# A change to a kernel

A Trainium2 kernel in raw Bass. Each change is traced through the code before it is run; then its result is given, and at the end why.

## The inputs

From the reference program:

~~~python
D_MODEL = 2048
BATCH = 1
SEQ = 256
DEPTH = 1
MLA_HEADS = 8
QK_NOPE = 128
QK_ROPE = 64
V_HEAD = 128
Q_LORA = 512
KV_LORA = 512
ROPE_THETA = 10000.0
SWA_Q_HEADS = 16
SWA_KV_HEADS = 2
SWA_GROUP = SWA_Q_HEADS // SWA_KV_HEADS
SWA_HEAD_DIM = 64
WINDOW = 128
BLOCK = 128
REL_BUCKETS = 32
REL_MAX_DIST = 128
MLP_HIDDEN = 4 * D_MODEL
EPS = 1e-6
MLA_WIDTH = MLA_HEADS * V_HEAD
SWA_WIDTH = SWA_Q_HEADS * SWA_HEAD_DIM
MIX_WIDTH = MLA_WIDTH + SWA_WIDTH
SWA_KV_WIDTH = SWA_KV_HEADS * SWA_HEAD_DIM
IN_WIDTH = Q_LORA + KV_LORA + QK_ROPE + SWA_WIDTH + 2 * SWA_KV_WIDTH
IN_SPLIT_POINTS = (
    Q_LORA,
    Q_LORA + KV_LORA,
    Q_LORA + KV_LORA + QK_ROPE,
    Q_LORA + KV_LORA + QK_ROPE + SWA_WIDTH,
    Q_LORA + KV_LORA + QK_ROPE + SWA_WIDTH + SWA_KV_WIDTH,
)
SGU_WIDTH = D_MODEL // 2
SGU_CHUNK = 128
SGU_GROUPS = 8
SGU_GROUP_DIM = SGU_WIDTH // SGU_GROUPS
HY_WIDTH = D_MODEL // 2
HY_ORDER = 2
HY_SHORT = 3
HY_EMB = 33
HY_BANDS = (HY_EMB - 1) // 2
def setup_inputs(seed=0):
    out = dict(first_inputs(seed))
    for name, value in second_inputs(seed + 1).items():
        if name != "x":
            out[name + "_2"] = value
    return out
def setup_inputs(seed=0):
    import zlib
    import numpy as np
    out = dict(_drawn_inputs(seed))
    spreads = {}
    factors = {'attn_norm': 3.325,
     'q_a_norm': 8.0,
     'kv_a_norm': 6.016,
     'sinks': 8.0,
     'b_ada_2': 8.0,
     'b_in_2': 8.0,
     'sgu_ln_g_2': 192.368,
     'sgu_ln_b_2': 200.0,
     'sgu_b_2': 200.0,
     'hy_conv_w_2': 2.876,
     'hy_conv_b_2': 8.0,
     'hy_w1_2': 7.767,
     'hy_b1_2': 8.0,
     'hy_w2_2': 6.526,
     'hy_b2_2': 8.0,
     'hy_freq_2': 8.0,
     'hy_w3_2': 5.813,
     'hy_skip_2': 2.994,
     'w_branch_b_2': 2.927,
     'b_o_2': 200.0,
     'ln1_b_2': 2.831,
     'b_m1_2': 8.0,
     'b_m2_2': 8.0,
     'ln2_b_2': 2.749,
     'sgu_w_2': 3.071}
    for name, (base, spread) in spreads.items():
        noise = np.random.default_rng([zlib.crc32(name.encode()), seed]).standard_normal(out[name].shape)
        drawn = base * np.exp(spread * noise) if base else spread * noise
        out[name] = __import__('jax').numpy.asarray(drawn.astype(out[name].dtype))
    for name, factor in factors.items():
        out[name] = (out[name] * factor).astype(out[name].dtype)
    return out
~~~

## The kernel

This version passes the check below. Parts that the changes do not touch are left out, as marked.

~~~python
import math
from contextlib import ExitStack
import concourse.bass as bass
import numpy as np
from concourse import mybir
F32 = mybir.dt.float32
F32R = mybir.dt.float32r
I32 = mybir.dt.int32
BF16 = mybir.dt.bfloat16
ALU = mybir.AluOpType
ACT = mybir.ActivationFunctionType
AX = mybir.AxisListType
P = 128
D = 2048
S = 256
NB = S // P
DC = D // P
# ... lines 18 to 23 left out
SWH = 16
# ... lines 25 to 30 left out
HYC = 24
# ... lines 32 to 35 left out
TILE = 2048
RING = 5
HIGH = 3
T_IN, T_KR, T_QB, T_KVB, T_WOUT = 0, 18, 19, 22, 26
T_MLP1 = 42
T_Z = 170
T_BA, T_BB, T_WO, T_MLP2 = 242, 250, 258, 274
SWA_0, MLA_0 = 9, T_WOUT
LAST = (T_Z - 1, T_MLP2 - 1, 401)
# ... lines 45 to 56 left out
U_IN, U_QB, U_KVB, U_WOUT, U_MLP1, U_Z = 0, 10, 16, 24, 32, 80
U_BA, U_BB, U_WO, U_MLP2, U_END = 116, 124, 132, 136, 184
# ... lines 59 to 63 left out
def stream_order():
    order, a = [("w", w) for w in range(T_MLP1 + 2)], 0
# ... lines 66 to 80 left out
ORDER = stream_order()
# ... lines 82 to 85 left out
    slot, use, held_by = [], [], []
    for n, (kind, i) in enumerate(ORDER):
# ... lines 88 to 96 left out
SLOT, USE, HELD_BY = slots()
def place(w):
    return WHERE["w", w]
def job(w):
# ... lines 101 to 104 left out
    if w < T_WOUT:
        return "pair", U_QB + 2 * (w - T_QB), 0
# ... lines 107 to 112 stand in the diff
    if T_BA <= w < T_BB:
        return "column", U_BA + w - T_BA, 0
    if T_BB <= w < T_WO:
        return "half", U_BA + w - T_BA, 0
    if T_WO <= w < T_MLP2:
        return "tok", U_WO + (w - T_WO) // 4, 4 * ((w - T_WO) % 4)
    t0, u0 = (T_MLP1, U_MLP1) if w < T_Z else (T_MLP2, U_MLP2)
    q, l = divmod(w - t0, QT)
# ... lines 121 to 125 left out
def begins(w):
    kind, u, k0 = job(w)
    return kind in ("column", "half", "pair", "narrow") or k0 == 0 or T_WOUT <= w < T_MLP1 and k0 == 8
def ends(w):
    kind, u, k0 = job(w)
    if T_WOUT <= w < T_MLP1:
        return k0 in (4, 12)
    return kind in ("column", "half", "pair", "narrow") or k0 == (12 if kind == "tok" else 8)
# ... lines 134 to 160 left out
def _program(nc, dram, out, ctx):
    names = {}
    def sem(name):
        if name not in names:
            names[name] = ctx.enter_context(nc.semaphore(name))
        return names[name]
# ... lines 167 to 172 left out
    w_lo = at("w_lo", [P, RING, TILE], F32R, 0)
    w_hi = at("w_hi", [P, HIGH, TILE], F32R, 40 * K)
    xs = at("xs", [P, DC, 2 * S], F32R, 64 * K)
    out_t = at("out_t", [P, DC, S], F32, 64 * K)
    resid = at("resid", [P, NB, D], F32, 96 * K)
# ... lines 178 to 185 left out
    ident = at("ident", [P, P], F32, o)
    ones = at("ones", [P, P], F32, o + 512)
    mod = at("mod", [P, 96], F32, o + 1024)
# ... lines 189 to 218 left out
    bias = at("bias", [P, SWH, 3 * P], F32, Z)
# ... lines 220 to 257 left out
    turned = at("turned", [P, 2, 4, S], F32, Z)
# ... lines 259 to 300 left out
    ps = ctx.enter_context(nc.psum_tensor("ps", [P, 8, 512], F32))
# ... lines 302 to 305 left out
    def f(ap):
        return ap.bitcast(F32)
# ... lines 308 to 310 left out
    cross_ready, squared, act_hi = sem("cross_ready"), sem("squared"), sem("act_hi")
    psum_free = [sem(f"psum_free_{i}") for i in range(2)]
# ... lines 313 to 319 stand in the diff
    def summed(e, u, w):
        if T_QB <= w < T_WOUT and u % 2 == 0:
# ... lines 322 to 328 stand in the diff
        return ps[:, 2 * (u % 2), :].rearrange("p (c s) -> p c s", c=2)
    def conv_bank(c):
        return ps[:, 4 + c // 2, (c % 2) * S:(c % 2) * S + S]
    def turned_bank(b):
        return ps[:, b:b + 2, :].rearrange("p b (h s) -> p (b h) s", h=2)
    def block(n):
        return slice(512 * n, 512 * n + 512)
    blk = ctx.enter_context(nc.Block())
    @blk.sync
    def _(sp):
        ws = dram["wstream"]
        def load(n):
            m = columns_of(ORDER[n][1]) if ORDER[n][0] == "w" else TILE
            sp.dma_start(stage[:, SLOT[n], 0:m], ws[n][:, 0:m]).then_inc(loaded[SLOT[n]], 16)
# ... lines 343 to 350 left out
        for t in range(NB):
            sp.dma_start(resid[:, t, :], dram["x"][:, t, :]).then_inc(sem("tokens_loaded"), 16)
        load(4)
        for n in range(RING, len(ORDER)):
            kind, k = ORDER[HELD_BY[n]]
# ... lines 356 to 366 left out
    def _(pool):
# ... lines 368 to 371 left out
        pool.dma_start(ident[:], dram["ident"]).then_inc(sem("consts_loaded"), 16)
# ... lines 373 to 387 left out
        def load_w3(i):
            n, half = divmod(i, 2)
# ... lines 390 to 404 left out
        pool.wait_ge(sem("seam_turned"), since("f", "turned") + 4)
# ... lines 406 to 446 left out
    def _(pe):
        def weights_moved(w, rhs, k0, nj, u, off, first, last, ready):
            for j in range(nj):
                k = k0 + j
                if ready is not None and j % 4 == 0:
                    pe.wait_ge(*ready(k // 4))
                for c in range(2):
                    a = off + (j * 2 + c) * P
                    o2 = acc(u)[:, c]
                    hi, lo = w_hi[:, w % HIGH, a:a + P], w_lo[:, SLOT[place(w)], a:a + P]
# ... lines 457 to 460 left out
        def narrow(w, rhs, u):
            for k in range(DC):
                o2 = acc(u)[0:ROPE, 0]
                a = slice(k * ROPE, k * ROPE + ROPE)
                hi, lo = w_hi[:, w % HIGH, a], w_lo[:, SLOT[place(w)], a]
# ... lines 466 to 469 left out
        def both_halves(w, rhs, k0, nj, u, first, last, ready, hook):
            for j in range(nj):
# ... lines 472 to 474 left out
                if ready is not None and j % 2 == 0:
                    pe.wait_ge(*ready(k // 2))
                end = last and j == nj - 1
                out = [ps[:, 2 * (u % 2) + c, :] for c in range(2)]
                hi = [w_hi[:, w % HIGH, (j * 2 + c) * P:(j * 2 + c) * P + P] for c in range(2)]
                lo = [w_lo[:, SLOT[place(w)], (j * 2 + c) * P:(j * 2 + c) * P + P] for c in range(2)]
                if end:
                    for c in range(2):
                        pe.matmul(out[c][:, S:2 * S], lo[c], rhs[:, k, 0:S], start=False, stop=False)
                for c in range(2):
                    mm = pe.matmul(out[c], hi[c], rhs[:, k, :], start=(first and j == 0), stop=end)
                if not end:
# ... lines 487 to 492 stand in the diff
                    k = k0 + j
                    a = j * 512
                    hi, lo = w_hi[:, w % HIGH, a:a + 512], w_lo[:, SLOT[place(w)], a:a + 512]
                    o2 = ps[:, 2 * (u % 2) + t, :]
                    x_hi, x_lo = rhs[:, k, t * P:t * P + P], rhs[:, k, S + t * P:S + t * P + P]
                    pe.matmul(o2, x_hi, hi, start=False, stop=False)
                    pe.matmul(o2, x_lo, hi, start=False, stop=False)
                    mm = pe.matmul(o2, x_hi, lo, start=False, stop=(j == 3))
# ... lines 501 to 503 left out
        def tokens_moved(w, rhs, k0, u, first, last):
            for j in range(4):
                k = k0 + j
                a = j * 512
                hi, lo = w_hi[:, w % HIGH, a:a + 512], w_lo[:, SLOT[place(w)], a:a + 512]
# ... lines 509 to 515 left out
        def column_by_column(w, rhs, u):
            for c in range(2):
                for k in range(SGUC):
                    a = (k * 2 + c) * P
                    o2 = one_bank(u)[:, c]
                    hi, lo = w_hi[:, w % HIGH, a:a + P], w_lo[:, SLOT[place(w)], a:a + P]
# ... lines 522 to 525 left out
        def tile(w, rhs, ready=None, hook=None):
            kind, u, k0 = job(w)
            first = begins(w)
            pe.wait_ge(lo_ready, w + 1)
            if first and u >= 2:
                pe.wait_ge(psum_free[u % 2], u // 2)
            if kind == "pair":
                weights_moved(w, rhs, 0, 4, u, 0, True, True, ready).then_inc(sem("half_done"), 1)
                if hook is not None:
                    hook()
# ... lines 536 to 541 stand in the diff
                mm = tokens_apart(w, rhs, k0, u) if w in LAST else tokens_moved(w, rhs, k0, u, first, ends(w))
            elif kind == "narrow":
                mm = narrow(w, rhs, u)
            elif kind == "column":
                mm = column_by_column(w, rhs, u)
            elif kind in ("up", "cross"):
                mm = both_halves(w, rhs, k0, 8, u, first, ends(w), ready, hook)
            else:
                if hook is not None:
                    weights_moved(w, rhs, k0, 4, u, 0, first, False, ready)
                    hook()
                    mm = weights_moved(w, rhs, k0 + 4, 4, u, 1024, False, ends(w), ready)
                else:
                    mm = weights_moved(w, rhs, k0, 8, u, 0, first, ends(w), ready)
            mm.then_inc(tile_done, 1)
        def stats(src, n, first, last, bank=4):
# ... lines 558 to 572 left out
        def turn_block(n, bank, first=None):
            for t in range(NB):
                if first is not None:
                    pe.wait_ge(first[0], first[1] + t + 1)
                for c in range(4):
                    a = 512 * n + P * c
                    mm = pe.transpose(ps[:, bank + c // 2, (c % 2) * S + t * P:(c % 2) * S + t * P + P],
                                      resid[:, t, a:a + P], ident[:])
            return mm
# ... lines 582 to 775 left out
                    mm.then_inc(sem("spectrum_made"), 1)
        def mlp(t0, u0, rhs_ready, hook=None, after=None):
# ... lines 778 to 787 stand in the diff
                    tile(w, hs, lambda g: (evac_done, u0 + QU * q + 2 * (g + 1)))
                else:
                    tile(w, hs)
                if t0 == T_MLP1:
                    filter_work(w - T_MLP1)
                if w == T_MLP2 + 2 * QT + 20:
                    pe.wait_ge(sem("gate_column"), 1)
                    turn_gate(80).then_inc(sem("gate_turned"), 1)
        mlp(T_MLP1, U_MLP1, lambda h: (sem("m_lo"), h // 2 + 1), after=lambda: m_turn(3))
        def turn_normed(name, n):
            if n == 1:
# ... lines 799 to 807 stand in the diff
                pe.wait_ge(sem("mixed_taken"), 1)
            else:
# ... lines 810 to 812 left out
            else:
                pe.wait_ge(evac_done, U_Z + 10 + 2 * half)
# ... lines 815 to 828 left out
        def back(i):
            pe.wait_ge(sem("y_made"), i + 1)
            for c in range(4):
                for j in range(2):
                    for m in range(2):
# ... lines 834 to 847 stand in the diff
                stats(sq[:, 1], 1, True, True, bank=4 + j).then_inc(sem("v_summed"), 1)
            if w in (T_Z + 19, T_Z + 21):
# ... lines 850 to 874 left out
        def turn_gate(c0):
            return pe.transpose(ps[0:DC, 6, 0:P], mod[:, c0:c0 + DC], ident[:])
# ... lines 877 to 881 left out
        pe.wait_ge(sem("yb_split"), 2)
        for w in range(T_BB, T_WO):
# ... lines 884 to 892 stand in the diff
                pe.wait_ge(sem("seam_normed"), since("ln2", "normed") + 4)
            elif n:
                pe.wait_ge(sem("seam_scaled"), since("ln2", "scaled") + n)
            turn_block(n, (4, 6, 0, 2)[n], (sem("seam_normed"), since("ln2", "normed")) if n == 0 else None).then_inc(sem("seam_turned"), 1)
    @blk.scalar
    def _(act):
        def split(w):
            n = place(w)
            act.wait_ge(loaded[SLOT[n]], 16 * USE[n])
            if w >= HIGH:
                act.wait_ge(tile_done, w - HIGH + 1)
            m = columns_of(w)
            act.activation(w_hi[:, w % HIGH, 0:m], stage[:, SLOT[n], 0:m], ACT.Copy).then_inc(hi_ready, 1)
# ... lines 906 to 919 left out
            act.activation(vb[:], va[:], ACT.Sqrt).then_inc(sem("root_ready"), 1)
        def token_root():
# ... lines 922 to 928 stand in the diff
            src = turned_bank(TURN[n])
            for i in (2, 3):
                k = 4 * n + i
# ... lines 932 to 947 stand in the diff
                a = resid[:, t, block(n)]
                if name == "f":
                    ins = act.activation(a, a, ACT.Copy, scale=r_tok[:, t:t + 1])
# ... lines 951 to 963 stand in the diff
        act.wait_ge(sem("cols_loaded"), 16)
        for g in range(4):
            act.wait_ge(sem(f"x_loaded_{g}"), 16)
            for i in range(4 * g, 4 * g + 4):
                act.activation(xin[:, i, 0:S], xraw[:, i, S:2 * S], ACT.Copy, scale=col("attn_norm", i)).then_inc(
# ... lines 969 to 979 left out
        def take_turned(b):
# ... lines 981 to 983 left out
            act.activation(prob_t[:, 0:4], ps[:, 6, :].rearrange("p (a b) -> p a b", b=P), ACT.Copy).then_inc(
                sem("probs_t_ready"), 1)
            act.activation(prob_t[:, 4:6], ps[:, 7, 0:2 * P].rearrange("p (a b) -> p a b", b=P), ACT.Copy).then_inc(
                sem("probs_t_ready"), 1)
        def latent(i):
# ... lines 989 to 992 left out
            for c in range(LC):
                act.activation((c_q, c_kv)[i][:, c, 0:S], c_raw[:, 4 * i + c, :], ACT.Copy,
                               scale=col(("q_a_norm", "kv_a_norm")[i], c)).then_inc(sem("c_hi"), 1)
# ... lines 996 to 1067 left out
        def head_hi(h):
            act.wait_ge(sem("head_valued"), h + 1)
            act.activation(xin[:, NH + h, 0:S], ps[:, 7, 0:S], ACT.Copy).then_inc(sem("head_hi"), 1)
        def m_hi(n):
            act.wait_ge(sem("m_turned"), n + 1)
            src = turned_bank(4 + 2 * (n % 2))
# ... lines 1074 to 1093 left out
        def take_up(u, w):
# ... lines 1095 to 1099 left out
                act.wait_ge(sem("block_squared"), 4)
            act.activation(tev[:, u % 2], ps[:, b:b + 2, S:2 * S], ACT.Copy).then_inc(cross_ready, 1)
            j = i % UPU
# ... lines 1103 to 1110 stand in the diff
            a = w - T_MLP1
            if a == 18:
                act.wait_ge(sem("hid_arg"), 1)
                act.activation(hid[0:64, :], hid_a[0:64, :], ACT.Sin).then_inc(sem("hid_sin"), 1)
            if a == 21:
# ... lines 1116 to 1118 left out
                act.activation(hid_k[:], hid[:], ACT.Copy).then_inc(sem("hid_hi"), 1)
            for i in range(4):
                if w == filter_tile(i) - 4:
                    act.wait_ge(sem("w3_loaded"), 64 * (i + 1))
                    act.activation(w3_hi[:], w3[:], ACT.Copy).then_inc(sem("w3_high"), 1)
            if a == 22:
                act.wait_ge(sem("delta_loaded"), 16)
                for j in range(NB):
                    act.activation(win[:, :, j, :], delta[:], ACT.Exp, scale=col("negt", j)).then_inc(
                        sem("win_ready"), 1)
            for i in range(4):
                if w == filter_tile(i) + 6:
# ... lines 1131 to 1133 left out
                    act.activation(k_made[:, 1:4:2], ps[:, 5:8:2, :], ACT.Copy).then_inc(sem("odd_taken"), 1)
            kind, u, _ = job(w)
            if kind == "up" and ends(w):
                take_up(u, w)
            n = u - U_Z + 4
            if n > 0 and job(w - 1)[1] == u - 1:
                square_block(n - 1, U_Z)
# ... lines 1141 to 1147 stand in the diff
                dst, fn = z_v[:, 2 * i:2 * i + 2, :], ACT.Gelu
            elif i < 8:
                dst, fn = z_u[:, 2 * i - 8:2 * i - 6, :], ACT.Gelu
            elif i < 28:
# ... lines 1152 to 1154 left out
            act.wait_ge(psum_free[u % 2], u // 2 + 1)
# ... lines 1156 to 1160 left out
        def middle_tap(u):
            act.wait_ge(psum_free[u % 2], u // 2 + 1)
            for c in range(2):
                k = 2 * (u - U_Z - 8) + c
                ins = act.activation(z_h[:, k, :], tev[:, u % 2, c], ACT.Identity, bias=col("conv_b", k),
                                     scale=col("conv_w", HYC + k))
            ins.then_inc(sem("middle_done"), 1)
        def take_input(i):
# ... lines 1169 to 1173 left out
            act.activation(u_tok[:], ps[:, 6:8, :], ACT.Copy).then_inc(sem("u_ready"), 1)
        def take_odd(i):
# ... lines 1176 to 1180 left out
            act.activation(v_spec[:, 1:4:2], ps[:, 5:8:2, :], ACT.Copy).then_inc(sem("odd_taken"), 1)
        act.wait_ge(sem("spectrum_stored"), 64)
        for w in range(T_Z, T_BA):
            split(w + 2)
            kind, u, _ = job(w)
# ... lines 1186 to 1201 left out
            if ends(w):
# ... lines 1203 to 1205 left out
                if 8 <= i < 20:
                    for c in range(2):
                        ins = act.activation(tev[:, u % 2, c], ps[:, b + c, S:2 * S], ACT.Identity,
                                             bias=col("b_in", 2 * i + c))
# ... lines 1210 to 1214 left out
            if w == T_Z + 17:
                act.wait_ge(sem("v_centered"), 2)
                for g in range(SGUC):
                    ins = act.activation(z_v[:, g, :], z_v[:, g, :], ACT.Identity, bias=col("sgu_b", g),
                                         scale=col("sgu_g", g))
                ins.then_inc(sem("v_normed"), 1)
            if w in (T_Z + 19, T_Z + 21):
                j = (w - T_Z - 19) // 2
                act.wait_ge(sem("vn_turned"), j + 1)
                act.activation(vn_tok[:, j].rearrange("p (a b) -> p a b", a=2), ps[:, 6:8, :], ACT.Copy).then_inc(
                    sem("vn_taken"), 1)
            if w == T_Z + 29:
                act.wait_ge(sem("gated"), 1)
                act.activation(y_a[:, :, 0:S], z_v[:], ACT.Copy).then_inc(sem("ya_hi"), 1)
        def take_yb(half):
            act.wait_ge(sem("conv_out"), 3 + half)
            act.wait_ge(tile_done, T_BA)
            act.activation(y_b[:, 4 * half:4 * half + 4, 0:S], z_h[:, 4 * half:4 * half + 4, :],
                           ACT.Copy).then_inc(sem("yb_hi"), 1)
        def take_gate(i):
# ... lines 1235 to 1237 left out
            act.activation(gate_t[:], ps[0:DC, 6, 0:P], ACT.Copy).then_inc(sem("gate_taken"), 1)
# ... lines 1239 to 1246 left out
        def mix_hi(u):
            act.wait_ge(sem("mix_ready"), u - U_BB + 1)
            c = 2 * (u - U_BB)
            act.activation(mixs[:, c:c + 2, 0:S], tev[:, u % 2], ACT.Copy).then_inc(sem("mix_hi"), 1)
        for w in range(T_BB, T_WO):
            split(w + 2)
# ... lines 1253 to 1264 stand in the diff
            kind, u, _ = job(w)
            if kind == "up" and ends(w):
                take_up(u, w)
            if w == T_MLP2 + 2 * QT + 21:
                take_gate(1)
        token_root()
        act.wait_ge(sem("seam_scaled"), since("ln2", "scaled") + 1)
        scale_block("ln2", 2)
        scale_block("ln2", 3)
        for n in range(4):
            act.wait_ge(sem("seam_turned"), since("ln2", "turned") + n + 1)
            src = turned_bank((4, 6, 0, 2)[n])
            for i in (2, 3):
                k = 4 * n + i
                ins = act.activation(out_t[:, k, :], src[:, i, :], ACT.Identity, bias=col("ln2_b", k),
                                     scale=col("ln2_g", k))
# ... lines 1281 to 1286 left out
    def _(dve):
        done = [0]
        def link(ins):
            ins.then_inc(sem("vec_step"), 1)
            done[0] += 1
            dve.wait_ge(sem("vec_step"), done[0])
        tt, ts, stt = dve.tensor_tensor, dve.tensor_scalar, dve.scalar_tensor_tensor
        def split(w):
            slot = SLOT[place(w)]
            dve.wait_ge(hi_ready, w + 1)
            m = columns_of(w)
            tt(w_lo[:, slot, 0:m], stage[:, slot, 0:m], f(w_hi[:, w % HIGH, 0:m]), ALU.subtract).then_inc(lo_ready, 1)
# ... lines 1299 to 1395 left out
        def chunk_steps(ch):
            part, half = divmod(ch, 2)
# ... lines 1398 to 1404 left out
        def take_bias(ch):
            dve.wait_ge(sem("bias_summed"), ch + 1)
            src = ps[:, 4 + 2 * (ch % 2):6 + 2 * (ch % 2), :].rearrange("p b (k g h) -> p h g (b k)", k=8, g=4)
# ... lines 1408 to 1525 left out
        def m_lo(n):
            dve.wait_ge(sem("m_hi"), n + 1)
            src = turned_bank(4 + 2 * (n % 2))
# ... lines 1529 to 1556 left out
        def condition(w):
            n = place(w) + 1
            kind, a = ORDER[n] if n < len(ORDER) else ("w", 0)
            if kind == "a":
                dve.wait_ge(loaded[SLOT[n]], 16 * USE[n])
                src = stage[:, SLOT[n], :]
                stt(src, src, 1.0, cond[:], ALU.mult, ALU.mult, accum_out=mod[:, a:a + 1]).then_inc(ada_mac, 1)
        def take_up(u, second):
# ... lines 1565 to 1574 left out
                took(tt(t, main, t, ALU.add), u)
            stt(t, t, 0.0, t, ALU.max, ALU.mult).then_inc(squared, 1)
            dve.wait_ge(act_hi, i + 1)
# ... lines 1578 to 1586 stand in the diff
                dve.wait_ge(sem("block_squared"), 4)
                link(dve.tensor_reduce(sum_[:], sums[:], AX.X, ALU.add))
                link(ts(var[:], sum_[:], 1.0 / D, EPS, ALU.mult, ALU.add))
# ... lines 1590 to 1597 left out
            if a == 22:
                dve.wait_ge(sem("hid_hi"), 1)
                tt(hid_k[64:P, :], hid[64:P, :], f(hid_k[64:P, :]), ALU.subtract).then_inc(sem("hid_split"), 1)
            for i in range(4):
                if w == filter_tile(i) - 3:
                    dve.wait_ge(sem("w3_high"), i + 1)
                    tt(w3_lo[:], w3[0:64], f(w3_hi[0:64]), ALU.subtract).then_inc(sem("w3_split"), 1)
# ... lines 1605 to 1611 left out
                if w == filter_tile(i) + 6:
                    dve.wait_ge(sem("odd_taken"), i + 1)
                    link(tt(k_made[:, 0:4:2], ps[:, 4:8:2, :], k_made[:, 1:4:2], ALU.add))
                    tt(k_made[:, 1:4:2], ps[:, 4:8:2, :], k_made[:, 1:4:2], ALU.subtract).then_inc(
# ... lines 1616 to 1618 left out
                if w == filter_tile(i) + 3:
                    tt(h_sd[:, 1], filt[:, 0], filt[:, 1], ALU.subtract).then_inc(sem("filters_added"), 1)
# ... lines 1621 to 1625 left out
            kind, u, _ = job(w)
# ... lines 1627 to 1642 left out
        def normed(name, n):
            for t in range(NB):
                a = resid[:, t, block(n)]
                if name == "f":
                    ins = ts(a, a, r_tok[:, t:t + 1], None, ALU.mult)
                else:
                    ins = ts(a, a, mean_var[:, t, 0:1], r_tok[:, t:t + 1], ALU.subtract, ALU.mult)
                ins.then_inc(sem("seam_normed"), 1)
# ... lines 1651 to 1666 stand in the diff
            for i in range(2):
                k = 4 * n + i
# ... lines 1669 to 1683 stand in the diff
        dve.wait_ge(sem("block_squared"), 8)
# ... lines 1685 to 1691 stand in the diff
            tt(v_spec[:, 1:4:2], ps[:, 4:8:2, :], v_spec[:, 1:4:2], ALU.subtract).then_inc(sem("u_taken"), 1)
            dve.wait_ge(sem("u_taken"), i + 1)
        def real_part(i):
# ... lines 1695 to 1697 left out
            link(tt(y_spec[:, 0:2], y_spec[:, 0:2], y_spec[:, 2:4], ALU.subtract))
# ... lines 1699 to 1702 left out
        def even_odd(i):
            tt(v_spec[:, 0:2], y_spec[:, 0:4:2], y_spec[:, 1:4:2], ALU.add)
            tt(v_spec[:, 2:4], y_spec[:, 0:4:2], y_spec[:, 1:4:2], ALU.subtract).then_inc(sem("y_made"), 1)
            dve.wait_ge(sem("y_made"), i + 1)
        def skip_add(i):
            n, half = divmod(i, 2)
# ... lines 1709 to 1716 left out
        def gate(i):
            n, half = divmod(i, 2)
            dve.wait_ge(evac_done, U_Z + 14 + 4 * n + 2 * half)
# ... lines 1720 to 1814 left out
        def mix_lo(u):
            c = 2 * (u - U_BB)
            dve.wait_ge(sem("mix_hi"), u - U_BB + 1)
            tt(mixs[:, c:c + 2, S:2 * S], tev[:, u % 2], f(mixs[:, c:c + 2, 0:S]), ALU.subtract).then_inc(evac_done, 1)
# ... lines 1819 to 1832 left out
        def last_block(u, row, i):
            for t in range(NB):
                if t == 0:
                    dve.wait_ge(sem("half_done"), 7 + i)
                else:
                    dve.wait_ge(tile_done, LAST[i - 1] + 1)
# ... lines 1839 to 1849 left out
                else:
                    ins.then_inc(evac_done, 1)
# ... lines 1852 to 1860 stand in the diff
            if w == T_WO + 6:
                second_scale()
            _, u, k0 = job(w)
            n = u - U_WO
            b = block(n)
            if k0 == 4:
# ... lines 1867 to 1880 left out
            elif ends(w):
# ... lines 1882 to 1885 left out
                for t in range(NB):
                    ins = tt(resid[:, t, b], resid[:, t, b], step_t[:, t], ALU.add)
                link(ins)
                moment(0, n)
                moment(1, n).then_inc(evac_done, 1)
# ... lines 1891 to 1897 stand in the diff
                split(w + 2)
                condition(w + 2)
            kind, u, _ = job(w)
            if w == T_MLP2 + 4:
                dve.wait_ge(sem("rows_loaded"), 64)
                dve.wait_ge(sem("seam_turned"), since("ln1", "turned") + 4)
# ... lines 1904 to 1909 left out
            if q == 2 and l == 18:
                dve.wait_ge(ada_mac, N_ADA)
                tt(mod[:, 80:96], mod[:, 80:96], col("b_ada", 80, DC), ALU.add).then_inc(sem("gate_column"), 1)
# ... lines 1913 to 1954 left out
        for n in range(4):
            dve.wait_ge(sem("seam_turned"), since("ln2", "turned") + n + 1)
            src = turned_bank((4, 6, 0, 2)[n])
# ... lines 1958 to 1961 left out
def tiles_of(w, n_units, rows):
    steps = rows // P
    t = w.reshape(steps, P, n_units, 2 * P)
    if steps == 16:
        t = t.reshape(2, 8, P, n_units, 2 * P).transpose(3, 0, 2, 1, 4)
    elif steps == 8:
        t = t.transpose(2, 1, 0, 3)
    else:
        t = t.reshape(4, P, n_units // 2, 2, 2 * P).transpose(2, 1, 3, 0, 4)
# ... lines 1971 to 1976 stand in the diff
    return v.reshape(-1, P).T
def lay_out(a):
    f32 = np.float32
    w = a["w_in"][0]
    cq, ckv, kr, q_s, k_s, v_s = np.split(w, np.cumsum([Q_LORA, KV_LORA, ROPE, SWH * SWD, P]), axis=1)
    pair = np.arange(SWH).reshape(2, NPAIR).T.reshape(-1)
    q_s = q_s.reshape(D, SWH, SWD)[:, pair].reshape(D, -1)
    kr = np.concatenate([kr.reshape(DC, P, ROPE).transpose(1, 0, 2).reshape(1, P, -1), np.zeros((1, P, TILE // 2), f32)],
                        axis=2)
    w_in = np.concatenate([k_s, v_s, q_s, cq, ckv], axis=1)
    qb = a["w_q_b"][0].reshape(Q_LORA, NH, P + ROPE)
    rope = qb[:, :, P:].reshape(Q_LORA, -1)
    w_qb = np.concatenate([qb[:, :, :P].reshape(Q_LORA, -1), rope], axis=1)
    kvb = a["w_kv_b"][0].reshape(KV_LORA, NH, 2, P)[:, :, ::-1].transpose(0, 2, 1, 3).reshape(KV_LORA, -1)
# ... lines 1991 to 2009 stand in the diff
    stream[at[:len(first)]] = first
    stream[at[len(first):]] = second
# ... lines 2012 to 2015 left out
    rel = np.stack([rel, np.concatenate([np.zeros((1, SWH), f32), rel[:-1]])], axis=1)
# ... lines 2017 to 2044 left out
    before = np.where(k > q, 0.0, MASKED).astype(f32)
# ... lines 2046 to 2048 left out
    turn = 2 * math.pi * np.outer(lags, np.arange(P) + 0.5) / (2 * S)
# ... lines 2050 to 2089 left out
~~~

## The check

Each version is built for the chip and then run in the instruction-level simulator with its race detector on. The run must end, and the outputs must be finite and agree with the reference within bounds. A version can fail by a data race, a semaphore race, a deadlock, NaN or inf, wrong values, a read of memory that it has not written, or a refusal by the build. The simulator fills memory that was never written with NaN and refuses most reads of bytes that still belong to an earlier tile. The race detector takes semaphore waits and drains, with what follows from them, as order. Queue order serves between TensorE's matmuls and transposes, except in the row-tile case below; on another engine it does not order a compute instruction's write after an earlier compute instruction's read, whatever the distance. It also counts as data races, when nothing orders them, two engines on one PSUM bank and 32-partition quadrant, reads included; two matmuls from different row tiles of one tiling mode into one bank and quadrant; and two Pool instructions in which different Q7 cores both read or both write the same 16 partitions, the cores being counted from each operand's start partition. A wait on an engine's compute instruction covers its earlier compute instructions. Most reads of SBUF or PSUM bytes last written under another tensor's name are refused, padding included.

## Change 1, to the kernel above

~~~diff
--- before.py
+++ after.py
@@ -107,6 +107,10 @@
     if w < T_MLP1:
         n, kq = WOUT_ORDER[w - T_WOUT]
         return "tok", U_WOUT + n + (4 if kq >= 2 else 0), 4 * kq
+    if w in (T_Z, T_Z + 1):
+        return "quad", U_Z, 4 * (w - T_Z)
+    if w in (T_MLP2, T_MLP2 + 1):
+        return "quad", U_MLP2, 4 * (w - T_MLP2)
     if T_Z <= w < T_BA:
         l = (0, 2, 1, 3)[w - T_Z] if w < T_Z + 4 else w - T_Z
         return "cross", U_Z + l // 2, 8 * (l % 2)
@@ -313,7 +317,7 @@
     evac_done = sem("evac_done")
     ada_mac = sem("ada_mac")
     def since(name, what):
-        return {"normed": 4, "scaled": 3, "hi": 5, "lo": 5}.get(what, 4) * ("f", "ln1", "ln2").index(name)
+        return {"normed": 4, "scaled": 3, "hi": 5, "lo": 5, "lower": 3, "upper": 3}.get(what, 4) * ("f", "ln1", "ln2").index(name)
     def acc(u):
         b = 2 * (u % 2)
         return ps[:, b:b + 2, 0:S]
@@ -322,7 +326,7 @@
             e.wait_ge(sem("half_done"), w - T_QB + 1)
         else:
             e.wait_ge(tile_done, w + 1)
-    TURN = (4, 6, 2, 4)
+    TURN = (4, 6, 4, 6)
     def filter_tile(i):
         return T_MLP1 + 24 + 11 * i
     def one_bank(u):
@@ -487,6 +491,23 @@
                     for c in range(2):
                         mm = pe.matmul(out[c][:, S:2 * S], lo[c], rhs[:, k, 0:S], start=False, stop=False)
             return mm
+        def two_units(w, rhs, k0, u, first, ready, hook):
+            for j in range(4):
+                k = k0 + j
+                if j == 2:
+                    hook()
+                if j % 2 == 0:
+                    pe.wait_ge(*ready(k // 2))
+                for v in range(2):
+                    out = [ps[:, 2 * ((u + v) % 2) + c, :] for c in range(2)]
+                    a = [1024 * v + (j * 2 + c) * P for c in range(2)]
+                    for c in range(2):
+                        pe.matmul(out[c], w_hi[:, w % HIGH, a[c]:a[c] + P], rhs[:, k, :], start=(first and j == 0),
+                                  stop=False)
+                    for c in range(2):
+                        mm = pe.matmul(out[c][:, S:2 * S], w_lo[:, SLOT[place(w)], a[c]:a[c] + P], rhs[:, k, 0:S],
+                                       start=False, stop=False)
+            return mm
         def tokens_apart(w, rhs, k0, u):
             for t in range(NB):
                 for j in range(4):
@@ -536,6 +557,10 @@
                 if u + 1 >= 2:
                     pe.wait_ge(psum_free[(u + 1) % 2], (u + 1) // 2)
                 mm = weights_moved(w, rhs, 0, 4, u + 1, 1024, True, True, ready)
+            elif kind == "quad":
+                if first:
+                    pe.wait_ge(psum_free[(u + 1) % 2], (u + 1) // 2)
+                mm = two_units(w, rhs, k0, u, first, ready, hook)
             elif kind == "tok":
                 if ready is not None:
                     pe.wait_ge(*ready(k0 // 4))
@@ -778,10 +803,8 @@
             for w in range(t0, t0 + 4 * QT):
                 q, l = divmod(w - t0, QT)
                 if l < UPT:
-                    if t0 == T_MLP2 and w == t0 + 1:
-                        pe.wait_ge(sem("seam_lower"), since("ln1", "lower") + 3)
-                        pe.wait_ge(sem("seam_upper"), since("ln1", "upper") + 3)
-                    tile(w, xs, rhs_ready if w < t0 + 4 else None, hook if w == t0 else None)
+                    turn = (lambda: hook(2 + w - t0)) if hook is not None and w < t0 + 2 else None
+                    tile(w, xs, rhs_ready if w < t0 + 4 else None, turn)
                     if after is not None and w == t0:
                         after()
                 elif l < UPT + 4:
@@ -799,9 +822,19 @@
                 pe.wait_ge(sem("seam_normed"), since(name, "normed") + 4)
             elif n:
                 pe.wait_ge(sem("seam_scaled"), since(name, "scaled") + n)
-            if n == 3:
-                pe.wait_ge(sem("seam_lo"), since(name, "lo") + 2)
-            turn_block(n, TURN[n], (sem("seam_normed"), since(name, "normed")) if n == 0 else None).then_inc(sem("seam_turned"), 1)
+            if n >= 2:
+                pe.wait_ge(sem("seam_lo"), since(name, "lo") + n)
+            if n == 0:
+                for half in range(2):
+                    for t in range(NB):
+                        pe.wait_ge(sem("seam_normed"), since(name, "normed") + t + 1)
+                        for c in range(2):
+                            a = P * (2 * half + c)
+                            mm = pe.transpose(ps[:, TURN[0] + half, c * S + t * P:c * S + t * P + P],
+                                              resid[:, t, a:a + P], ident[:])
+                    mm.then_inc(sem("seam_turned" if half else "first_turned"), 1)
+                return
+            turn_block(n, TURN[n]).then_inc(sem("seam_turned"), 1)
         def turn_input(i):
             n, half = divmod(i, 2)
             if i == 0:
@@ -834,14 +867,11 @@
                         mm = pe.matmul(conv_bank(c)[:, j * P:j * P + P], v_spec[:, 2 * j + m, c * P:c * P + P],
                                        idft[:, m, j * P:j * P + P], start=(m == 0), stop=(m == 1))
             mm.then_inc(sem("conv_made"), 1)
-        for n in range(3):
+        for n in range(2):
             turn_normed("f", n)
         for w in range(T_Z, T_BA):
-            if w == T_Z + 1:
-                pe.wait_ge(sem("seam_lower"), since("f", "lower") + 3)
-                pe.wait_ge(sem("seam_upper"), since("f", "upper") + 3)
             tile(w, xs, (lambda h: (sem("seam_lo"), since("f", "lo") + (h + 1 if h < 2 else h // 2 + 2))) if w < T_Z + 4 else None,
-                 (lambda: turn_normed("f", 3)) if w == T_Z else None)
+                 (lambda: turn_normed("f", 2 + w - T_Z)) if w < T_Z + 2 else None)
             if w in (T_Z + 10, T_Z + 14):
                 j = (w - T_Z - 10) // 4
                 pe.wait_ge(sem("v_folded"), j + 1)
@@ -884,9 +914,9 @@
             tile(w, y_b)
         for w in range(T_WO, T_MLP2):
             tile(w, mixs, (lambda g: (evac_done, U_BB + 2 * (g + 1))) if w < T_WO + 4 else None)
-        for n in range(3):
+        for n in range(2):
             turn_normed("ln1", n)
-        mlp(T_MLP2, U_MLP2, lambda h: (sem("seam_lo"), since("ln1", "lo") + (h + 1 if h < 2 else h // 2 + 2)), hook=lambda: turn_normed("ln1", 3))
+        mlp(T_MLP2, U_MLP2, lambda h: (sem("seam_lo"), since("ln1", "lo") + (h + 1 if h < 2 else h // 2 + 2)), hook=lambda n: turn_normed("ln1", n))
         pe.wait_ge(evac_done, U_END)
         for n in range(4):
             if n == 1:
@@ -922,7 +952,18 @@
             roots[1] += 1
             act.wait_ge(sem("token_var_ready"), roots[1])
             act.activation(root_[:], var[:], ACT.Sqrt).then_inc(sem("token_root_ready"), 1)
-        def normed_hi(name, n, sh, sc, w):
+        def first_hi(name, sh, sc):
+            src = turned_bank(TURN[0])
+            for half in range(2):
+                if half:
+                    act.wait_ge(sem("seam_turned"), since(name, "turned") + 1)
+                else:
+                    act.wait_ge(sem("first_turned"), ("f", "ln1").index(name) + 1)
+                for k in (2 * half, 2 * half + 1):
+                    ins = act.activation(xs[:, k, 0:S], src[:, k, :], ACT.Identity, bias=mod[:, sh + k:sh + k + 1],
+                                         scale=mod[:, sc + k:sc + k + 1])
+                ins.then_inc(sem("seam_hi"), 1)
+        def normed_hi(name, n, sh, sc):
             act.wait_ge(sem("seam_turned"), since(name, "turned") + n + 1)
             if n >= 2:
                 act.wait_ge(sem("seam_lo"), since(name, "lo") + n)
@@ -932,16 +973,8 @@
                 ins = act.activation(turned[:, n % 2, i], src[:, i, :], ACT.Identity,
                                      bias=mod[:, sh + k:sh + k + 1], scale=mod[:, sc + k:sc + k + 1])
             ins.then_inc(sem("seam_upper"), 1)
-            if n == 0:
-                act.wait_ge(sem("seam_lower"), since(name, "lower") + 1)
-                act.activation(xs[:, 0:2, 0:S], turned[:, 0, 0:2], ACT.Copy).then_inc(sem("seam_hi"), 1)
-                act.wait_ge(sem("seam_upper"), since(name, "upper") + 1)
-                act.activation(xs[:, 2:4, 0:S], turned[:, 0, 2:4], ACT.Copy).then_inc(sem("seam_hi"), 1)
-                return
-            if n == 2:
-                split(w)
-            act.wait_ge(sem("seam_upper"), since(name, "upper") + n + 1)
-            act.wait_ge(sem("seam_lower"), since(name, "lower") + n + 1)
+            act.wait_ge(sem("seam_upper"), since(name, "upper") + n)
+            act.wait_ge(sem("seam_lower"), since(name, "lower") + n)
             act.activation(xs[:, 4 * n:4 * n + 4, 0:S], turned[:, n % 2], ACT.Copy).then_inc(sem("seam_hi"), 1)
         def scale_block(name, n):
             for t in range(NB):
@@ -951,13 +984,14 @@
                 else:
                     ins = act.activation(a, a, ACT.Identity, bias=rt[:, t:t + 1], scale=r_tok[:, t:t + 1])
             ins.then_inc(sem("seam_scaled"), 1)
-        def into_stage(name, sh, sc, w):
+        def into_stage(name, sh, sc):
             act.wait_ge(sem("seam_scaled"), since(name, "scaled") + 1)
             scale_block(name, 2)
-            normed_hi(name, 0, sh, sc, w)
+            first_hi(name, sh, sc)
+            normed_hi(name, 1, sh, sc)
             scale_block(name, 3)
-            for n in range(1, 4):
-                normed_hi(name, n, sh, sc, w)
+            for n in range(2, 4):
+                normed_hi(name, n, sh, sc)
         act.wait_ge(sem("ones_ready"), 1)
         act.activation(warm[:], ones[:, 0:2], ACT.Copy)
         split(0)
@@ -1103,8 +1137,7 @@
             act.wait_ge(squared, i + 1)
             act.activation(hs[:, 2 * j:2 * j + 2, 0:S], tev[:, u % 2], ACT.Copy).then_inc(act_hi, 1)
         for w in range(T_MLP1, T_Z):
-            if w not in LAST:
-                split(w + 2)
+            split(w + 2)
             if w == T_MLP1:
                 square_block(3, U_MLP1)
                 m_hi(3)
@@ -1141,7 +1174,7 @@
         act.activation(root_[:], r_two[:], ACT.Sqrt)
         square_block(3, U_Z, True)
         token_root()
-        into_stage("f", 0, 16, T_Z + 1)
+        into_stage("f", 0, 16)
         def take_z(u):
             i = u - U_Z
             if i < 4:
@@ -1253,12 +1286,11 @@
             if w > T_BB:
                 mix_hi(U_BB + w - T_BB - 1)
         for w in range(T_WO, T_MLP2):
-            if w not in LAST:
-                split(w + 2)
+            split(w + 2)
             if w == T_WO:
                 mix_hi(U_WO - 1)
         token_root()
-        into_stage("ln1", 48, 64, T_MLP2 + 1)
+        into_stage("ln1", 48, 64)
         for w in range(T_MLP2, N_TILES):
             if w + 2 < N_TILES:
                 split(w + 2)
@@ -1578,9 +1610,8 @@
             tt(hs[:, 2 * j:2 * j + 2, S:2 * S], t, f(hs[:, 2 * j:2 * j + 2, 0:S]), ALU.subtract).then_inc(
                 evac_done, 1)
         for w in range(T_MLP1, T_Z):
-            if w not in LAST:
-                split(w + 2)
-                condition(w + 2)
+            split(w + 2)
+            condition(w + 2)
             if w == T_MLP1:
                 m_lo(3)
             if w == T_MLP1 + 1:
@@ -1651,16 +1682,23 @@
         def minus_mean():
             return stt(rt[:], mean_var[:, :, 0], -1.0, r_tok[:], ALU.mult, ALU.mult)
         def normed_lo(name, n):
-            if n == 0:
-                for i in range(2):
-                    dve.wait_ge(sem("seam_hi"), since(name, "hi") + i + 1)
-                    a = slice(2 * i, 2 * i + 2)
-                    tt(xs[:, a, S:2 * S], turned[:, 0, a], f(xs[:, a, 0:S]), ALU.subtract).then_inc(
-                        sem("seam_lo"), 1)
-                return
             dve.wait_ge(sem("seam_hi"), since(name, "hi") + n + 2)
             tt(xs[:, 4 * n:4 * n + 4, S:2 * S], turned[:, n % 2], f(xs[:, 4 * n:4 * n + 4, 0:S]),
                ALU.subtract).then_inc(sem("seam_lo"), 1)
+        def first_block(name, sh, sc):
+            src = turned_bank(TURN[0])
+            for half in range(2):
+                if half:
+                    dve.wait_ge(sem("seam_turned"), since(name, "turned") + 1)
+                else:
+                    dve.wait_ge(sem("first_turned"), ("f", "ln1").index(name) + 1)
+                for k in (2 * half, 2 * half + 1):
+                    ins = ts(turned[:, 0, k, :], src[:, k, :], mod[:, sc + k:sc + k + 1], mod[:, sh + k:sh + k + 1],
+                             ALU.mult, ALU.add)
+                link(ins)
+                dve.wait_ge(sem("seam_hi"), since(name, "hi") + half + 1)
+                a = slice(2 * half, 2 * half + 2)
+                tt(xs[:, a, S:2 * S], turned[:, 0, a], f(xs[:, a, 0:S]), ALU.subtract).then_inc(sem("seam_lo"), 1)
         def normed_lower(name, n, sh, sc):
             dve.wait_ge(sem("seam_turned"), since(name, "turned") + n + 1)
             src = turned_bank(TURN[n])
@@ -1669,15 +1707,13 @@
                 ins = ts(turned[:, n % 2, i, :], src[:, i, :], mod[:, sc + k:sc + k + 1], mod[:, sh + k:sh + k + 1],
                          ALU.mult, ALU.add)
             ins.then_inc(sem("seam_lower"), 1)
-        def into_stage(name, sh, sc, w):
+        def into_stage(name, sh, sc):
             normed(name, 0)
             normed(name, 1)
-            normed_lower(name, 0, sh, sc)
-            normed_lo(name, 0)
+            first_block(name, sh, sc)
             normed_lower(name, 1, sh, sc)
             normed_lo(name, 1)
             normed_lower(name, 2, sh, sc)
-            split(w)
             normed_lo(name, 2)
             normed_lower(name, 3, sh, sc)
             normed_lo(name, 3)
@@ -1685,7 +1721,7 @@
         link(dve.tensor_reduce(sum_[:], sums[:], AX.X, ALU.add))
         token_rsqrt(sum_[:], D, EPS)
         dve.nop().then_inc(sem("seam_scaled"), 1)
-        into_stage("f", 0, 16, T_Z + 1)
+        into_stage("f", 0, 16)
         def join(i):
             dve.wait_ge(sem("odd_taken"), 4 + i + 1)
             link(tt(v_spec[:, 0:4:2], ps[:, 4:8:2, :], v_spec[:, 1:4:2], ALU.add))
@@ -1852,9 +1888,8 @@
         def means():
             token_rsqrt(mean_var[:, :, 1], 1, LN_EPS)
         for w in range(T_WO, T_MLP2):
-            if w not in LAST:
-                split(w + 2)
-                condition(w + 2)
+            split(w + 2)
+            condition(w + 2)
             if w == T_WO:
                 mix_lo(U_WO - 2)
                 mix_lo(U_WO - 1)
@@ -1891,7 +1926,7 @@
         dve.wait_ge(evac_done, U_MLP2)
         means()
         minus_mean().then_inc(sem("seam_scaled"), 1)
-        into_stage("ln1", 48, 64, T_MLP2 + 1)
+        into_stage("ln1", 48, 64)
         for w in range(T_MLP2, N_TILES):
             q, l = divmod(w - T_MLP2, QT)
             if w + 2 < N_TILES:
@@ -1971,6 +2006,9 @@
     return t.reshape(-1, P, TILE)
 def by_halves(t):
     return np.concatenate([t[[0, 2, 1, 3]], t[4:]])
+def by_quarters(t):
+    both = [np.concatenate([t[0][:, a:a + TILE // 2], t[2][:, a:a + TILE // 2]], axis=1) for a in (0, TILE // 2)]
+    return np.concatenate([np.stack(both), t[[1, 3]], t[4:]])
 def token_tiles(w):
     return w.reshape(4, 4, P, 4, 512).transpose(3, 0, 2, 1, 4).reshape(16, P, TILE)
 def columns(v):
@@ -1991,19 +2029,19 @@
     wo = a["w_out"][0]
     wo = token_tiles(np.concatenate([wo[NH * P:].reshape(SWH, SWD, D)[pair].reshape(-1, D), wo[:NH * P]], axis=0))
     wo = wo[[4 * n + k for n, k in WOUT_ORDER]]
-    def mlp(up, down):
+    def mlp(up, down, begin):
         up, down = up[0], down[0]
         for q in range(4):
             t = tiles_of(up[:, q * D:(q + 1) * D], 8, D)
-            yield by_halves(t) if q == 0 else t
+            yield begin(t) if q == 0 else t
             yield token_tiles(down[q * D:(q + 1) * D])
     first = np.concatenate([tiles_of(w_in, 9, D), kr, tiles_of(w_qb, 6, Q_LORA), tiles_of(kvb, 8, KV_LORA),
-                            wo, *mlp(a["w_up"], a["w_down"])])
+                            wo, *mlp(a["w_up"], a["w_down"], by_halves)])
     gates = D // 2 * 5
     order = np.r_[D // 2:D, 0:D // 2, D:gates, gates + D:gates + 2 * D, gates:gates + D]
-    second = np.concatenate([by_halves(tiles_of(a["w_in_2"][0][:, order], 36, D)), tiles_of(a["w_branch_a_2"][0], 8, D // 2),
+    second = np.concatenate([by_quarters(tiles_of(a["w_in_2"][0][:, order], 36, D)), tiles_of(a["w_branch_a_2"][0], 8, D // 2),
                              tiles_of(a["w_branch_b_2"][0], 8, D // 2), token_tiles(a["w_o_2"][0]),
-                             *mlp(a["w_m1_2"], a["w_m2_2"])])
+                             *mlp(a["w_m1_2"], a["w_m2_2"], by_quarters)])
     ada = np.ascontiguousarray(a["w_ada_2"][0].T).reshape(N_ADA, P, TILE)
     stream = np.empty((N_TILES + N_ADA, P, TILE), f32)
     at = np.array([place(i) for i in range(N_TILES)])
~~~

### Trace

1. Hunks in order.
- `job`: tiles T_Z, T_Z+1, T_MLP2, T_MLP2+1 become "quad", k0 = 0, 4.
- `since`: "lower" and "upper" count 3 per stage.
- `TURN` becomes (4, 6, 4, 6).
- `two_units`: one tile feeds units u and u+1, banks 0 to 3.
- `tile`: quad branch waits on `psum_free[(u+1)%2]`.
- `mlp`: the `seam_lower`/`seam_upper` waits go; the hook runs on the first two tiles.
- `turn_normed`: waits `seam_lo` + n for n >= 2; n == 0 is split into halves, banks 4 and 5, with new semaphore `first_turned`.
- T_Z loop and ln1 seam: two turns ahead, turns 2 and 3 in hooks; waits removed.
- ACT `first_hi`: new, reads `turned_bank(4)`, writes `xs` high half.
- ACT `normed_hi`: n == 0 branch and `split(w)` removed, counts shifted by one.
- ACT `into_stage`: order changed; `split(w + 2)` now also for w in LAST.
- DVE: `split`/`condition` also for w in LAST; `first_block` is new, reads `turned_bank(4)`, writes `turned[:, 0]` and `xs` low half.
- Host: `by_quarters` layout.

2. Layout against `two_units`. With steps == 16, `tiles_of` gives t[0] = unit 0, k 0..7, and t[2] = unit 1, k 0..7. Each k takes 256 columns. `both[0]` holds unit 0 k 0..3 and then unit 1 k 0..3; `both[1]` holds k 4..7. The index `a = 1024*v + (j*2+c)*P` with k = k0 + j fits this. Tiles +2 and +3 are t[1] and t[3]. The old map gives l = 1 for T_Z+2 (unit U_Z, k0 8) and l = 3 for T_Z+3 (unit U_Z+1, k0 8), which agrees. The `job` lines for T_MLP2+2 and +3 are left out.

3. Accumulation flags. U_Z = 80 gives banks 0,1 for v = 0 and banks 2,3 for v = 1. `begins` is true at k0 == 0 only. `start=(first and j == 0)` falls on a full 512-column matmul into each of the four banks. The lo matmuls add into columns 256:512, whose bits that matmul set. `ends` for quad needs k0 == 8, so it is false for 0 and 4; the units close on tiles +2 and +3. The values accumulate once per k.

4. PSUM release before the quad. The general wait is `psum_free[0] >= 40` and the new one is `psum_free[1] >= 40`. Units 78 and 79 are the 40th even and 40th odd units, so both bank pairs are released. Banks 2 and 3 are no longer a turn target, which is why the removed `seam_lower`/`seam_upper` waits on PE are not needed.

5. Semaphore counts per stage. `seam_hi`: `first_hi` gives 2, `normed_hi` for n = 1..3 gives 3, total 5. `seam_lo`: 2 + 3 = 5. `seam_upper` and `seam_lower`: n = 1..3, total 3, matching the new `since` entries and the waits on "+ n". `seam_turned`: half 1 of n = 0 plus n = 1..3 gives 4. `first_turned` is 1 for "f" and 2 for "ln1". All constants agree.

6. Deadlock question in the hooks. Tile T_Z: j = 0 waits `seam_lo >= 1`. At j = 2 the hook runs `turn_normed("f", 2)`, which waits `seam_scaled >= 2` (ACT `scale_block(name, 2)`, first in `into_stage`) and `seam_lo >= 2` (end of `first_block`). Neither needs later PE work. Tile T_Z+1: h = 2 waits `seam_lo >= 3`, from `normed_lo(1)`, which needs `seam_hi >= 3` from `normed_hi(1)` and turn 1, already issued. Its hook waits `seam_scaled >= 3` (`scale_block(name, 3)` after `normed_hi(1)`) and `seam_lo >= 3`. No cycle appears in these lines.

7. The moved splits. At w = 169, `split(171)` on ACT waits `tile_done >= 169`, meaning tile 168 is done, and `loaded` for its slot. It now comes before `square_block(3, U_Z, True)`. Tile 168 does not need that block. The slot release through `HELD_BY` is in lines left out. `w_hi` slot 171 % 3 = 0 was last read by tile 168, and that wait covers it.

8. Reuse of turn banks. Turn 2 rewrites banks 4 and 5 after `seam_lo >= 2`. That increment follows DVE's `link(ins)` on its reads and the wait `seam_hi >= 2` on ACT's reads, so both readers are finished. Turn 3 rewrites banks 6 and 7 after `seam_lo >= 3`, which follows `seam_hi >= 3`, itself behind `seam_upper >= 1` and `seam_lower >= 1`. The write-after-read is ordered in both cases.

9. PE write against readers in turn 0. Half 0 writes bank 4 and increments `first_turned`; half 1 writes bank 5 and increments `seam_turned`. `turned_bank(4)` maps index (b h): k = 0,1 is bank 4 and k = 2,3 is bank 5. Readers of bank 4 run while PE writes bank 5, a different bank, so this pair is clean.

10. ACT against DVE on the same bank. Does anything separate the two readers of bank 4?
- ACT `first_hi`, half 0: `act.wait_ge(sem("first_turned"), ...)`, then `act.activation(xs[:, k, 0:S], src[:, k, :], ...)` for k = 0, 1. This reads bank 4 on all 128 partitions.
- DVE `first_block`, half 0: `dve.wait_ge(sem("first_turned"), ...)`, then `ts(turned[:, 0, k, :], src[:, k, :], ...)` for k = 0, 1. This reads the same bank and quadrants.
- DVE's wait on `seam_hi` comes after `link(ins)`, so after its PSUM reads.
- ACT's earlier waits in `into_stage` are `seam_scaled >= since + 1`, raised by DVE before `normed(name, 0)`, and `first_turned`. Neither follows DVE's `ts` reads.
- ACT cannot be ordered ahead either: DVE meets no ACT semaphore between `into_stage`'s start and those reads.

The Trainium skill, PSUM — Partial Sum Buffer, states that a ScalarE read and a VectorE read on one bank and quadrant collide, and the check counts that pair as a data race. The earlier version kept them apart: DVE took i in range(2), the first bank, and ACT took i in (2, 3), the second. The new code puts both engines on bank 4 with no order. This is a bank conflict at the "f" seam.

11. Half 1 repeats the question on bank 5. Both engines wait `seam_turned >= since + 1`. DVE has by then waited only for `seam_hi >= since + 1`, which covers ACT's half 0. ACT's half-1 reads of bank 5 stay unordered with DVE's, which is a second conflict. The "ln1" seam repeats both.

12. Remaining places. `turned[:, 0]` is written by DVE in `first_block` and read by DVE after `link`. ACT rewrites `turned[:, 0, 2:4]` at n = 2 after `seam_lo >= 2`, which is ordered. DVE's `normed_lower(2)` rewrites `turned[:, 0, 0:2]` after `seam_turned >= 3`, which follows PE's wait on `seam_lo >= 2`. The operands of `first_hi` (PSUM input, pointer scale and bias, F32R output) are forms ACT uses elsewhere in the kernel and are legal for ScalarE. The low half is computed from DVE's value minus ACT's rounded value, so hi + lo equals DVE's value. No new buffer is allocated; one semaphore is added.

13. Weighing. Layout, flags, counts and the hook waits close on printed lines. The unordered ACT and DVE reads of bank 4 in steps 10 and 11 lack an ordering edge on every schedule and are met at the "f" seam, before tile T_Z. The unseen slot release in step 7 is only a possible earlier stall. The forecast is a data race, as a PSUM bank conflict between `first_hi` and `first_block`.

Verdict before the run: it fails with a data race (chance of passing: 4 in 100).

### Result

The version failed with a data race.

~~~text
PsumBankConflict: PSUM bank conflict (core 0): Activation READ(ps) and the earlier DVE READ(ps) both use PSUM bank 4, partitions 0-31, and nothing orders them: the earlier instruction is DVE instruction #722 and engine Activation is only synchronized with DVE instructions through #718.
Prior Instruction I-18966 : DVE TensorScalarPtr out=[dt.float32@turned_129_set+256:[[2048, 128], [1, 256]]] in=[dt.float32@ps_set+2304:[[4096, 128], [1, 256]], dt.float32@mod_61_set+17:[[96, 128], [1, 1]], dt.float32@mod_61_set+1:[[96, 128], [1, 1]]] op0=AluOpType.mult reverse0=False op1=AluOpType.add reverse1=False apply_transpose=False is_tensor_scalar_addr=False is_scalar_tensor_tensor=False is_tensor_tensor_scan=False negate_second_output=False  update:S[vec_step]++1
Current Instruction I-16222 : ACT Activation wait:S[first_turned]>=1 out=[dt.float32r@xs_52_set:[[8192, 128], [1, 256]]] in=[dt.float32@ps_set+2048:[[4096, 128], [1, 256]], dt.float32@mod_61_set:[[96, 128], [1, 1]], dt.float32@mod_61_set+16:[[96, 128], [1, 1]], 0] func=ActivationFunctionType.Identity 
~~~

## Trying a fix

Step 10 already found it. Current I-16222 is `first_hi` reading bank 4 at `ps_set+2048` after `first_turned`. Prior I-18966, DVE #722, is the k = 1 `ts` of `first_block` at `ps_set+2304`, while Activation is synchronized only through #718. Step 11's bank 5 pair and both seams need the same order: DVE's reads after `seam_hi`.

~~~diff
--- before.py
+++ after.py
@@ -1693,9 +1693,9 @@
                 else:
                     dve.wait_ge(sem("first_turned"), ("f", "ln1").index(name) + 1)
+                dve.wait_ge(sem("seam_hi"), since(name, "hi") + half + 1)
                 for k in (2 * half, 2 * half + 1):
                     ins = ts(turned[:, 0, k, :], src[:, k, :], mod[:, sc + k:sc + k + 1], mod[:, sh + k:sh + k + 1],
                              ALU.mult, ALU.add)
                 link(ins)
-                dve.wait_ge(sem("seam_hi"), since(name, "hi") + half + 1)
                 a = slice(2 * half, 2 * half + 2)
                 tt(xs[:, a, S:2 * S], turned[:, 0, a], f(xs[:, a, 0:S]), ALU.subtract).then_inc(sem("seam_lo"), 1)
~~~

Moving the existing wait ahead of `ts` puts each DVE read after ACT's reads of that bank, in both halves and at both seams; ACT's half 1 on bank 5 may meet DVE's half 0 on bank 4, which are different banks. `first_hi` waits only for PE, so no cycle arises, and every count stays. `link` still orders `ts` before `tt`. What remains is a hidden fault in the moved splits or in left-out lines, a moderate risk. Chance of passing: 83 in 100.

The patched version passed the check.

The pass confirms that DVE's reads behind `seam_hi` clear the reported bank 4 pair and leave no other reported fault, in the simulator only: the patched version was not run on a chip. The patch cures the fault. ACT still writes `xs` straight from PSUM. What it gives up is the overlap of the two engines' reads within a half. Bank 5 and the "ln1" seam are mended by the same line, and no run tested them apart. The forecast's risk from left-out lines was a guess that the pass did not bear out.

## Why change 1 failed

The rule comes from the Trainium skill, PSUM — Partial Sum Buffer, and the message agrees: two engines on one bank and quadrant collide, reads included, even at disjoint columns. Before the change, the split of the first turned block by bank protected these reads, with no semaphore between the two readers.

By the same page, a chip raises `PSUM_COLLISION` and returns wrong read data when the reads overlap in time; this was not run on a chip.

The trace in hindsight. Step 10 decided it and holds: it named bank 4, both waits on `first_turned` and the late `seam_hi` wait. Step 13 misnames step 11's reads, which are of bank 5, as reads of bank 4. Step 11's conflict on bank 5 follows from the code, but the message does not report it, and the patched version orders that pair too. Step 2 (the `job` lines for T_MLP2+2 and +3), step 4 (where `psum_free` is raised) and step 7 (the slot release through `HELD_BY`) rested on left-out lines. The failing run reached the "f" seam, so step 7's stall did not come first. The patched version keeps the quad tiles, the layout and the moved splits, and its pass settles those doubts in the simulator only.

To carry over. When a change makes two engines access PSUM, work out the bank and the 32-partition quadrants of each engine's slice. Where both meet in one bank and quadrant, they need an order between them, from a semaphore wait or from what follows from one, even if both only read. A shared wait on the producer does not give the two readers that order.
